# A change to a kernel

A Trainium2 kernel in raw Bass. Each change is traced through the code before it is run; then its result is given, and at the end why.

## The inputs

From the reference program:

~~~python
D_MODEL = 1024
BATCH = 1
SEQ = 256
DEPTH = 2
DEC_BATCH = 8
DEC_SEQ = 8
PAST_LEN = 2048
PAGE_SIZE = 128
N_EVEN = (DEPTH + 1) // 2
N_ODD = DEPTH // 2
RET_HEADS = 4
RET_DK = D_MODEL // 8
RET_DV = D_MODEL // 8
ML_HEADS = 4
ML_DK = D_MODEL // 8
ML_DV = D_MODEL // 8
ML_CONV = 4
HG_HEADS = 8
HG_DK = D_MODEL // 8
HG_DV = D_MODEL // 8
D_FF = 2816
N_EXPERTS = 8
TOP_K = 2
D_FF_EXPERT = 2816
RET_CHUNK = 128
ML_CHUNK = 128
HG_CHUNK = 16
ROPE_BASE = 10000.0
EPS = 1e-6
FORGET_BIAS_LO = 3.0
FORGET_BIAS_HI = 6.0
RET_W = RET_HEADS * RET_DV
ML_W = ML_HEADS * ML_DV
HG_W = HG_HEADS * HG_DV
AB_SPLITS = (RET_HEADS * RET_DK, RET_HEADS * RET_DK, RET_W, RET_W,
             ML_HEADS * ML_DK, ML_HEADS * ML_DK, ML_W, ML_W, ML_HEADS, ML_HEADS)
AB_IN = sum(AB_SPLITS)
C_SPLITS = (HG_HEADS * HG_DK, HG_HEADS * HG_DK, HG_W, HG_W)
C_IN = sum(C_SPLITS)
kernel_name = 'hybrid_retnet_mlstm_hgrn2_moe_step'
~~~

The reference program's inputs, by name, type and shape:

~~~text
x_prompt: float32 [1, 256, 1024]
x_sample: float32 [8, 8, 1024]
state_ret: float32 [1, 8, 4, 128, 128]
state_mlstm_c: float32 [1, 8, 4, 128, 128]
state_mlstm_n: float32 [1, 8, 4, 128]
state_mlstm_m: float32 [1, 8, 4]
state_conv: float32 [1, 8, 3, 1024]
state_hgrn: float32 [1, 8, 8, 128, 128]
ln_mix: float32 [2, 1024]
ln_ffn: float32 [2, 1024]
ln_final: float32 [1024]
w_in_ab: float32 [1, 1024, 4104]
b_gates_ab: float32 [1, 8]
conv_w_ab: float32 [1, 4, 1024]
conv_b_ab: float32 [1, 1024]
ret_gn: float32 [1, 512]
ml_gn: float32 [1, 512]
w_out_ab: float32 [1, 1024, 1024]
w_in_c: float32 [1, 1024, 4096]
hg_lower: float32 [2, 1024]
hg_gn: float32 [1, 1024]
w_out_c: float32 [1, 1024, 1024]
w_ffn_gate: float32 [1, 1024, 2816]
w_ffn_up: float32 [1, 1024, 2816]
w_ffn_down: float32 [1, 2816, 1024]
w_router: float32 [1, 1024, 8]
b_router: float32 [1, 8]
w_moe_gate: float32 [1, 8, 1024, 2816]
w_moe_up: float32 [1, 8, 1024, 2816]
w_moe_down: float32 [1, 8, 2816, 1024]
~~~

## The kernel

This version passes the check below. Parts that the changes do not touch are left out, as marked.

~~~python
import math
from contextlib import ExitStack
import numpy as np
import concourse.bass as bass
from concourse import mybir
F32 = mybir.dt.float32
I32 = mybir.dt.int32
F32R = mybir.dt.float32r
ALU = mybir.AluOpType
ACT = mybir.ActivationFunctionType
AX = mybir.AxisListType
P = 128
D = 1024
KD = D // P
TP = 256
NB, TS = 8, 8
SMP = NB * TS
NT = TP + SMP
BLK = [(0, 128), (128, 128), (256, 64)]
H4 = 4
HG = 8
DH = 128
FF = 2816
FT = FF // P
NE = 8
PAST = 2048
EPS = 1e-6
NCONV = 4
XW = 3 + TP + NB * (3 + TS)
CW = XW - 3
SX = 3 + TP
FC = 256
NFC = FF // FC
UNIT = 2048
DSTAGE = 2
DSPLIT = 2
NST = 3
CH = 1024
CHW = [1024, 1024, 768]
NCH = 3
NUNIT = 35
SLOT_OF = [int(s) for s in "01230123012301230123012301230120312"]
STAGE_OF = [int(s) for s in "01234560123456012345601234560123456"]
NSPLIT = 4
NSTAGE = 7
CAP = 128
NBLOCK = 3 * NE
NZERO = 12
BIG = 1024.0
GAMMA = [1.0 - 2.0 ** (-5.0 - h) for h in range(H4)]
GROUP = {"rq": 0, "rk": 1, "rv": 2, "rg": 3, "mq": 4, "mk": 5, "mv": 6, "mo": 7}
AB_STEPS = [(w.rstrip("0123456789"), int("0" + w.lstrip("abcdefghijklmnopqrstuvwxyz_"))) for w in """
    rq x0 x1 x2 x3 x4 x5 x6 x7 carry gates rk rope0 rope1 columns rv score0 score1 mq0 mq1 along weigh0 mq2 along weigh1 conv0 center0 conv1
    silu0 mq3 state0 wh wl wh state1 conv2 wl score2 conv3 silu1 mk0 mk1 silu2 wh silu3 score3 weigh2 mk2
    along weigh3 silu4 wl state2 conv4 mv0 conv5 mk3 state3 conv6 wh silu5 shift4 wh mv1 wl silu6 mv2 mv3
    conv7 center1 silu7 wl mv4 score4 mv5 mo0 weigh4 wh shift5 wl mo1 state4 score5 wh center2 wl mo2
    finish4 weigh5 finish5 center3 center4 conv_out rg0 state5 center5 var0 root0 shift6 score6 mo3 weigh6
    mix0 mix1 wh mix2 gate0 wl rg1 shift7 finish6 score7 mix3 gate1 wh state6 mix4 mix5 wl center6 weigh7
    rg2 finish7 gate2 rg3 center7 gate3 h4 h5 state7 h0 h1 h2 h3
""".split()]
# ... lines 61 to 70 stand in the diff
    turn6 gate2 gate3 state5 turn7 g6 out6 sq6 silug1 mixc0 mixc1 mixc2 mixc3 h0 h1 h2 h3 out7 sq7 gate4 gate5
    mixc4 mixc5 h4 h5 varc1 rootc1 g7 state6 silug2 gate6 gate7 mixc6 h6 mixc7 h7 wh wl state7
""".split()]
CONST = {}
_at = 0
for _name, _width in (("ident", P), ("ones", P), ("inv_d", P), ("eps", 1), ("pick", 16), ("center", P),
                      ("cos", NT), ("sin", NT), ("decay", H4 * 320), ("qdec", H4 * SMP), ("kdec", 3 * H4),
                      ("mmask", 192), ("reset", NT), ("minrow", NT), ("level", 7 * P),
                      ("bmask", NB), ("hmask", NB // 2), ("rowbase", 3 * NE), ("tri", P), ("tie", 64), ("slot", CAP)):
    CONST[_name] = (_at, _width)
    _at += _width
NCONST = _at
NFIRST = CONST["pick"][0]
PRM = {}
_at = 0
for _name, _rows in (("ln_mix", 16), ("ln_ffn", 16), ("conv_w", 32), ("conv_b", 8),
                     ("ret_gn", 4), ("ml_gn", 4), ("hg_lower", 16), ("hg_gn", 8)):
    PRM[_name] = _at
    _at += _rows
NPRM = _at
def constants():
    c = np.zeros((P, NCONST), np.float32)
    def put(name, value):
        a, w = CONST[name]
        value = np.asarray(value, np.float64).reshape(len(value), w)
        c[:len(value), a:a + w] = value.astype(np.float32)
    p = np.arange(P)
    put("ident", np.eye(P))
    put("ones", np.ones((P, P)))
    put("inv_d", np.full((P, P), 1.0 / D))
    pick = np.zeros((P, 16))
    pick[:, KD - 1] = 1.0 / DH
    put("pick", pick)
    put("center", np.eye(P) - 1.0 / DH)
    half = DH // 2
    inv = (10000.0 ** (-(np.arange(half, dtype=np.float32) / np.float32(half)).astype(np.float64))).astype(np.float32)
    pos = np.concatenate([np.arange(TP), PAST + np.tile(np.arange(TS), NB)]).astype(np.float32)
    ang = (pos[None, :] * inv[:, None]).astype(np.float32).astype(np.float64)
    put("cos", np.concatenate([np.cos(ang), np.cos(ang)]))
    put("sin", np.concatenate([np.sin(ang), -np.sin(ang)]))
    scale = DH ** -0.5
    s, t = p[:, None], np.arange(TP)[None, :]
    s8, t8 = np.arange(SMP)[:, None], np.arange(SMP)[None, :]
    same = (s8 // TS == t8 // TS) & (t8 >= s8)
    decay = np.zeros((P, H4, 320))
    qdec = np.zeros((P, H4, SMP))
    kdec = np.zeros((P, 3, H4))
    for h, g in enumerate(GAMMA):
        decay[:, h, :TP] = np.where(t >= s, g ** np.maximum(t - s, 0), 0) * scale
        decay[:SMP, h, TP:] = np.where(same, g ** np.maximum(t8 - s8, 0), 0) * scale
        qdec[:, h, :] = (g ** (np.arange(SMP) % TS + 1.0))[None, :] * scale
        kdec[:, 0, h] = g ** (TP - 1.0 - p)
        kdec[:, 1, h] = g ** (TP - 1.0 - P - p)
        kdec[:SMP, 2, h] = g ** (TS - 1.0 - np.arange(SMP) % TS)
    put("decay", decay)
    put("qdec", qdec)
    put("kdec", kdec)
    mmask = np.zeros((P, 192))
    mmask[:, :P] = np.where(p[None, :] >= s, 0, -1e30)
    mmask[:SMP, P:] = np.where(same, 0, -1e30)
    put("mmask", mmask)
    start = np.zeros(NT, bool)
    start[0] = True
    start[TP::TS] = True
    put("reset", np.tile(np.where(start, 0.0, 1.0), (P, 1)))
    put("minrow", np.tile(np.where(start, -3e38, 3e38), (P, 1)))
    level = np.zeros((P, 7, P))
    for j in range(7):
        m = 1 << j
        level[:, j, :] = (s // (2 * m) == p[None, :] // (2 * m)) & (s % (2 * m) < m) & (p[None, :] % (2 * m) >= m)
    put("level", level)
    put("bmask", (np.arange(SMP)[:, None] // TS == np.arange(NB)[None, :]))
    put("hmask", (p[:, None] // TS % (NB // 2) == np.arange(NB // 2)[None, :]))
    put("rowbase", np.tile(CAP * np.arange(NE), (P, 3)))
    put("tri", s < p[None, :])
    e = np.arange(NE)
    put("tie", np.tile((e[None, :] < e[:, None]).reshape(1, 64), (P, 1)))
    put("slot", np.tile(np.arange(CAP), (P, 1)))
    put("eps", np.full((P, 1), EPS))
    return c
def trunk_kernel(nc, A, O):
    with ExitStack() as ctx:
# ... lines 153 to 184 left out
        def spread_row(u):
            return ident[:, u:u + 1].to_broadcast([P, P])
# ... lines 187 to 199 left out
        V = region(7680, 3, D)
# ... lines 201 to 216 left out
        PH = region(23296, HG, 448)
# ... lines 218 to 244 left out
        WH = [parts(f"w_hi_{i}", at, UNIT) for i, at in enumerate(SLOT_AT)]
        WL = [parts(f"w_lo_{i}", at + UNIT, UNIT) for i, at in enumerate(SLOT_AT)]
# ... lines 247 to 255 left out
        assert NU == NUNIT == len(SLOT_OF) == len(STAGE_OF)
        turn_of = {u: p for p, u in enumerate(UNITS)}
        gate_end = {turn_of[("g", c, KD // 2 - 1)]: c for c in range(NCH)}
        up_end = {turn_of[("u", c, KD // 2 - 1)]: c for c in range(NCH)}
        gate_last, up_last = {c: p for p, c in gate_end.items()}, {c: p for p, c in up_end.items()}
        after_turn = {turn_of[("g", 1, 1)]: 0, turn_of[("d", 0, 1)]: 1, turn_of[("d", 1, 1)]: 2}
        after_spread = turn_of[("d", 1, 3)]
        def unit_size(p):
            return UNIT if UNITS[p][0] == "d" else 2 * CHW[UNITS[p][1]]
        def bank_columns(c):
            return [(g, slice(g * 512, min((g + 1) * 512, CHW[c]))) for g in range(2)]
        def distance(table, p):
            return next(d for d in range(1, NU) if table[(p - d) % NU] == table[p])
        CREDIT = max(distance(SLOT_OF, p) for p in range(NSPLIT))
        ahead = {}
        step = -1
        for n in range(NSPLIT, NU + NSPLIT):
            step = max(step, n - distance(SLOT_OF, n % NU), 0)
            ahead.setdefault(step, []).append(n)
        stage_uses = [STAGE_OF.count(s) for s in range(NSTAGE)]
        SRC = small[:, 0:24].rearrange("p (c r h) -> p c r h", c=3, r=2)
        NS0 = small[:, 24:56]
        NRAW = small[:, 56:92].rearrange("p (h n) -> p h n", n=9)
        NOUT = small[:, 92:128]
        LB = small[:, 128:136]
        OMLB = small[:, 136:144]
        LBT = small[:, 144:168].rearrange("p (a b) -> p a b", b=8)
        QE = small[:, 168:296].rearrange("p (a b) -> p a b", b=SMP)
        WPS = small[:, 296:424].rearrange("p (a b) -> p a b", b=SMP)
        rows = sb("rows", [P, 6, NT])
        I_R, B_R, SRC_R, NGM_R, MT_R, WE_R = [rows[0:H4, i, :] for i in range(6)]
        Z_R, L_R, T_R = [ROW[0:H4, i, :] for i in range(3)]
        wprow = sb("wprow", [P, SMP])
        SPO = sb("SPO", [P, 2, DH])
        ES = C("decay")[:, 0:HG * SMP].rearrange("p (h n) -> p h n", n=SMP)
        NTO = region(24624 + 0, P)[0:36]
        LGT = region(7680, NT)[0:NE]
        LG = region(7168, 3, NE)
        CMP = region(7192, 3, 64)
        CM2 = region(7384, 3, 64)
        SELM = region(7576, 3, NE)
        RANK = region(7600, 3, NE)
        ROW1 = region(7624, 3, NE)
        ROW2 = region(7648, 3, NE)
        GATE = sb("GATE", [P, 3, NE])
        AT2 = sb("AT2", [P, 3, NE])
        ROW_OF = sb("ROW_OF", [P, 2, 3])
        IDX = sb("IDX", [P, 2, 3], I32)
        GATE_OF = sb("GATE_OF", [P, 2, 3])
        SS = sb("SS", [P, 3])
        FETCH = sb("FETCH", [P, 2])
        WARM = 18
        ZERO = sb("ZERO", [P, 256])
        XD = nc.dram_tensor("expert_rows", [(NBLOCK + 1) * CAP, D], F32).ap()
        XDB = XD.rearrange("(b p) d -> p b d", p=CAP)
        XDN = XD[CAP:(NBLOCK + 1) * CAP, :].rearrange("(b p) d -> p b d", p=CAP)
        LROW, G1 = sb("LROW", [P, 3]), sb("G1", [P, 3])
        WLAST = hT.rearrange("p k n -> p (k n)")[:, 2 * KD * CAP:2 * KD * CAP + 3 * CAP].rearrange("p (i s) -> p i s", s=CAP)
        SLAST = rows[:, 0, :]
        V1 = sb("V1", [P, 3])
        GROW = 32 + H4
        WGH, WGL = parts("wgate_hi", AT_ARENA + 20472, KD, GROW), parts("wgate_lo", AT_ARENA + 20472 + KD * GROW, KD, GROW)
        RND = sb("RND", [P, 4])
        NIT = sb("NIT", [1, 2], I32)
        rsq = sb("rsq", [P, NT])
        MDEC = sb("MDEC", [P, 2, NB])
        RS = sb("RS", [P, 3])
        RTOK = sb("RTOK", [P, 3])
        HS = rows[0:KD, 0:2, :]
        XSQ = region(0, D)
        ONE = region(10240, 3, CAP)
        DST = [ring[:, i * UNIT:(i + 1) * UNIT] for i in range(DSTAGE)]
        DWH = [parts(f"dense_hi_{i}", AT_RING + (DSTAGE + 2 * i) * UNIT, UNIT) for i in range(DSPLIT)]
        DWL = [parts(f"dense_lo_{i}", AT_RING + (DSTAGE + 2 * i + 1) * UNIT, UNIT) for i in range(DSPLIT)]
        w_ab = A["w_in_ab"][0].rearrange("(k p) n -> p k n", p=P)
        w_oab = A["w_out_ab"][0].rearrange("(k p) n -> p k n", p=P)
        w_c = A["w_in_c"][0].rearrange("(k p) n -> p k n", p=P)
        w_oc = A["w_out_c"][0].rearrange("(k p) n -> p k n", p=P)
        w_fg = A["w_ffn_gate"][0].rearrange("(k p) n -> p k n", p=P)
        w_fu = A["w_ffn_up"][0].rearrange("(k p) n -> p k n", p=P)
# ... lines 336 to 345 stand in the diff
        stage_landed = [S(f"stage_landed_{s}") for s in range(NSTAGE)]
        def unit_view(n, buffers):
            kind = plan[n][0]
            w = buffers[n % len(buffers)]
            if kind == "fd":
                return w[:, 0:FT // 2 * P].rearrange("p (k n) -> p k n", n=P)
            return w[:, 0:UNIT].rearrange("p (k n) -> p k n", n=512 if kind == "ab" and plan[n][1] in WIDE else 256)
        def unit_flat(n, buffers):
            return buffers[n % len(buffers)][:, 0:FT // 2 * P if plan[n][0] == "fd" else UNIT]
        rings = {"act": (0, 4), "dve": (4, 4), "tail_act": (0, 3), "tail_dve": (3, 5)}
        filled = {kind: S(f"filled_for_{kind}") for kind in rings}
        emptied = {kind: S(f"emptied_by_{kind}") for kind in rings}
        count = {kind: 0 for kind in rings}
        user_of = {}
        ticket = {}
        unit_read = {}
        halves_used = []
        def bank_of(kind, n):
            first, size = rings[kind]
            return banks[first + n % size]
        def after_fill(eng, name):
            kind, n = ticket[name]
            eng.wait_ge(filled[kind], n + 1)
        def after_empty(eng, name):
            kind, n = ticket[name]
            eng.wait_ge(emptied[kind], n + 1)
        def halves(X, j):
            m = 1 << j
            if j >= 3:
                w = X[:, :, 0:TP]
                if j == 7:
                    return w[:, :, 0:P], w[:, :, P:TP], w[:, :, P - 1:P]
                w = w.rearrange("p h (n m) -> p h n m", m=2 * m)
                return w[:, :, :, 0:m], w[:, :, :, m:2 * m], w[:, :, :, m - 1:m]
            w = X.rearrange("p h (n m) -> p (h n) m", m=2 * m)
            return w[:, :, 0:m], w[:, :, m:2 * m], w[:, :, m - 1:m]
        block = ctx.enter_context(nc.Block())
        @block.tensor
        def _(pe):
            mm = nc.tensor.matmul
            part = {"act": "act", "dve": "dve", "tile": "act"}
            def open_bank(kind, ahead=0):
                kind = part[kind]
                n = count[kind] + ahead
                b = bank_of(kind, n)
                if b.name in user_of:
                    before, m = user_of[b.name]
                    pe.wait_ge(emptied[before], m + 1)
                return b
            def close_bank(kind, ins, name):
                kind = part[kind]
                assert name not in ticket
                n = count[kind]
                ticket[name] = (kind, n)
                user_of[bank_of(kind, n).name] = (kind, n)
                count[kind] += 1
                ins.then_inc(filled[kind], 1)
            def need_unit(*key):
                n = place[key]
                pe.wait_ge(S("dense_split"), n + 1)
                return unit_view(n, DWH), unit_view(n, DWL)
            def used_unit(key, kind, name):
                unit_read[place[key]] = (filled[ticket[name][0]], ticket[name][1] + 1)
            def product3(out, left, right, start, stop):
                mm(out, left[0], right[0], start=start, stop=False)
                mm(out, left[0], right[1], start=False, stop=False)
                return mm(out, left[1], right[0], start=False, stop=stop)
            def tile_parts(w, cols, src, kind, name, ks, ready=None):
                b = open_bank(kind)
                for k in range(ks):
                    if ready is not None:
                        pe.wait_ge(S(ready), k + 1)
                    ins = product3(b[:, 0:NT], [x[:, k, cols:cols + P] for x in w], [x[:, k, :] for x in src],
                                   k == 0, k == ks - 1)
                    if k == ks - 1:
                        close_bank(kind, ins, name)
                    yield
            def gemm_tile(*args):
                for _ in tile_parts(*args):
                    pass
# ... lines 426 to 455 left out
            def group_tiles(src, c, first):
                for half in range(2):
                    key = ("ab", c, half)
                    w = need_unit(*key)
                    for j in range(4):
                        b = open_bank("act", j if half == 0 else 0)
                        for q in range(4):
                            k = 4 * half + q
# ... lines 464 to 467 left out
                        if half == 1:
# ... lines 469 to 471 left out
                    if half == 0:
# ... lines 473 to 476 left out
            def group_tokens(src, c, tag):
                for half in range(2):
                    key = ("ab", c, half)
                    w = need_unit(*key)
                    for i, (t0, tn) in enumerate(BLK):
                        b = open_bank("dve", i if half == 0 else 0)
                        for q in range(4):
                            k = 4 * half + q
                            ins = product3(b[0:tn, :], [x[:, k, t0:t0 + tn] for x in src], [x[:, q, :] for x in w],
                                           k == 0, k == KD - 1)
                        if half == 1:
                            close_bank("dve", ins, (tag, i))
                    if half == 0:
# ... lines 490 to 494 left out
            def mean_squares(tag):
# ... lines 496 to 504 left out
                close_bank("act", ins, (tag, "ms"))
            def token_roots(tag):
# ... lines 507 to 510 left out
                close_bank("act", ins, (tag, "rt"))
# ... lines 512 to 730 left out
            def projection_out(kind, src, heads):
                out = {"oab": "mix0_h", "oc": "mix1_h"}[kind]
# ... lines 733 to 763 left out
            for m in range(KD):
                b = open_bank("dve")
                for half in range(2):
                    w = need_unit("fd", m, half)
                    for q in range(FT // 2):
                        k = FT // 2 * half + q
# ... lines 770 to 773 left out
                    if half == 0:
                        ins.then_inc(S("fd_half_used"), 1)
                        unit_read[place[("fd", m, 0)]] = (S("fd_half_used"), m + 1)
                close_bank("dve", ins, ("fd", m))
                used_unit(("fd", m, 1), "dve", ("fd", m))
# ... lines 779 to 821 left out
            for n, (name, u) in enumerate(C_STEPS):
# ... lines 823 to 839 left out
                elif name == "ms":
                    mean_squares("n2")
                elif name == "rt":
# ... lines 843 to 861 left out
            projection_out("oc", (HH_O, HL_O), "hn1")
# ... lines 863 to 920 left out
            def expert_round(it, last):
                def gate_or_up(kind, c, q):
# ... lines 923 to 930 left out
                    wh, wl = [w[SLOT_OF[p]][:, 0:unit_size(p)].rearrange("p (k n) -> p k n", n=CHW[c]) for w in (WH, WL)]
                    for j in range(2):
                        k = 2 * q + j
                        for g, at in bank_columns(c):
                            out = banks[(0 if kind == "g" else 2) + g][:, 0:at.stop - at.start]
                            ins = product3(out, (XGH[:, k, :], XGL[:, k, :]), (wh[:, j, at], wl[:, j, at]),
# ... lines 937 to 944 left out
                def down(c, r):
# ... lines 946 to 951 left out
                    wh, wl = [w[SLOT_OF[p]][:, :].rearrange("p (j n) -> p j n", n=D) for w in (WH, WL)]
                    for j in range(2):
                        ff = slice(AT_AT[c] + (2 * r + j) * P, AT_AT[c] + (2 * r + j + 1) * P)
                        for g in range(2):
                            at = slice(g * 512, (g + 1) * 512)
                            ins = product3(banks[4 + g][:, :], (ATH[:, ff], ATL[:, ff]), (wh[:, j, at], wl[:, j, at]),
# ... lines 958 to 989 left out
        def _(sp):
# ... lines 991 to 995 left out
            def load_dense(n):
                if n >= DSTAGE:
                    sp.wait_ge(S("dense_split"), n - DSTAGE + 1)
                key, c, half = plan[n]
                v = unit_view(n, DST)
                sem = dense_landed[n % DSTAGE]
                if key == "ffn":
                    at = slice(c * FC + half * P, c * FC + half * P + P)
                    sp.dma_start(v[:, :, 0:P], w_fg[:, :, at]).then_inc(sem, 16)
                    sp.dma_start(v[:, :, P:2 * P], w_fu[:, :, at]).then_inc(sem, 16)
                elif key == "fd":
                    src = w_fd[:, half * (FT // 2):(half + 1) * (FT // 2), c * P:(c + 1) * P]
                    sp.dma_start(v[:, 0:5, :], src[:, 0:5, :]).then_inc(sem, 16)
                    sp.dma_start(v[:, 5:11, :], src[:, 5:11, :]).then_inc(sem, 16)
                elif key == "ab" and c in WIDE:
                    for k in range(4 * half, 4 * half + 4, 2):
                        src = w_ab[:, k:k + 2, c * 512:(c + 1) * 512]
                        sp.dma_start(v[:, k - 4 * half:k - 4 * half + 2, :], src).then_inc(sem, 16)
                else:
                    at = slice(c * 512 + half * 256, c * 512 + (half + 1) * 256)
                    src = {"ab": w_ab, "oab": w_oab, "c": w_c, "oc": w_oc}[key][:, :, at]
                    sp.dma_start(v[:, 0:4, :], src[:, 0:4, :]).then_inc(sem, 16)
                    sp.dma_start(v[:, 4:8, :], src[:, 4:8, :]).then_inc(sem, 16)
            for n in range(NDENSE):
                load_dense(n)
                piece = n - place[("ffn", 2, 0)]
                if 0 <= piece < NZERO:
# ... lines 1023 to 1025 left out
                    sp.dma_start(flat[:, piece * size:(piece + 1) * size, :], ZERO[:, :].unsqueeze(1).to_broadcast(
# ... lines 1027 to 1058 left out
            after_fill(sp, ("oc", KD - 1))
# ... lines 1060 to 1074 left out
            gain = A["ln_final"].rearrange("(o d) -> o d", o=1).to_broadcast([P, D])
# ... lines 1076 to 1086 left out
        def _(act):
# ... lines 1088 to 1128 left out
            def root(tag):
                b = take((tag, "ms"))
# ... lines 1131 to 1244 left out
            for name, u in AB_STEPS:
# ... lines 1246 to 1263 left out
                elif name == "wh":
# ... lines 1265 to 1343 left out
            for name, u in C_STEPS:
# ... lines 1345 to 1350 left out
                elif name == "rt":
                    b = take(("n2", "rt"))
                    fn(RTOK[:, 0:2], b[:, 0:2], ACT.Copy)
                    free(fn(RTOK[0:SMP, 2:3], b[0:SMP, 2:3], ACT.Copy))
                elif name == "wh":
# ... lines 1356 to 1393 left out
            projected_out("oc", "n3")
            root("n3")
            b = take(("n3", "rt"))
            fn(RTOK[:, 0:2], b[:, 0:2], ACT.Copy)
            free(fn(RTOK[0:SMP, 2:3], b[0:SMP, 2:3], ACT.Copy))
            after_empty(act, ("n3", "rt"))
# ... lines 1400 to 1481 left out
        def _(dve):
# ... lines 1483 to 1532 left out
            def scale_of(tag):
                after_empty(dve, (tag, "ms"))
# ... lines 1535 to 1558 left out
            def gate_rows():
# ... lines 1560 to 1572 left out
                m0 = mrow[:, :].unsqueeze(2).to_broadcast([H4, NB, TS])
# ... lines 1574 to 1578 left out
                v.tensor_tensor(WE_R[:, 0:TP], SRC_R[:, 0:TP], NGM_R[:, TP - 1:TP].to_broadcast([H4, TP]), ALU.add)
                v.tensor_tensor(seq(WE_R), seq(SRC_R), seq(NGM_R)[:, :, TS - 1:TS].to_broadcast([H4, NB, TS]),
# ... lines 1581 to 1594 left out
            def rope(r):
# ... lines 1596 to 1598 left out
                wide = lambda ap, n: ap.unsqueeze(1).to_broadcast([n, H4, NT])
# ... lines 1600 to 1633 left out
            def mlstm_score(u):
# ... lines 1635 to 1647 left out
                step(v.tensor_copy(MDEC[:, u % 2, :].unsqueeze(2), wps[:, :, TS - 1:TS]))
                v.tensor_tensor(no, n0, MDEC[:, u % 2, :].unsqueeze(2), ALU.mult)
                dve.wait_ge(S("qe0"), u + 1)
                v.tensor_tensor(wps, qe, n0.to_broadcast([P, NB, TS]), ALU.mult).then_inc(S("qn"), 1)
# ... lines 1652 to 1676 left out
            def mlstm_state(u):
# ... lines 1678 to 1681 left out
                v.tensor_tensor(no, no, NRAW[:, h, 1:9].unsqueeze(2), ALU.add)
# ... lines 1683 to 1685 left out
            for name, u in AB_STEPS:
# ... lines 1687 to 1703 left out
                elif name == "wl":
                    split_dense()
                elif name == "mv":
                    half, i = u // 3, u % 3
                    tn, at = BLK[i][1], 512 + 256 * half
                    free(v.tensor_copy(V[0:tn, i, at:at + 256], take((("V", 0, 1), half, i))[0:tn, 0:256]))
# ... lines 1710 to 1758 left out
                    add_squares(tag, KD - 1)
                else:
                    v.memset(HN[SMP:P, 2, :], 0.0)
                split_dense()
                scale_of(tag)
            head_reciprocals("hn0", 1)
            for u in HEADS[1]:
                after_empty(dve, ("cen", u))
                scaled_head(OR, "hn0", u)
                mixed_low("mix0", OR, u, HL_A, u)
            split_dense()
            bound = prm[:, PRM["hg_lower"]:PRM["hg_lower"] + 16].rearrange("p (a b) -> p a b", b=8)
            step(v.tensor_tensor(LBT[:, 2, :], bound[:, 0, :], bound[:, 1, :], ALU.max))
            v.tensor_tensor(LBT[:, 0, :], bound[:, 0, :], LBT[:, 2, :], ALU.subtract)
            v.tensor_tensor(LBT[:, 1, :], bound[:, 1, :], LBT[:, 2, :], ALU.subtract).then_inc(S("lb_max"), 1)
            dve.wait_ge(S("lb_exp"), 1)
            step(v.tensor_tensor(LBT[:, 2, :], LBT[:, 0, :], LBT[:, 1, :], ALU.add))
            step(v.reciprocal(LBT[:, 2, :], LBT[:, 2, :]))
            step(v.tensor_tensor(LB, LBT[:, 1, :], LBT[:, 2, :], ALU.mult))
            step(v.tensor_scalar(OMLB, LB, -1.0, 1.0, ALU.mult, ALU.add))
            dve.wait_ge(S("stores"), 16 * 6)
            projected_out("oab", "n1", 0, U_F, HL_F, HH_F)
            for f in range(FT + 1):
                if f < FT:
                    b = take(("fg", f))
                    free(v.tensor_tensor(SG[:, f % NSG, :], b[:, 0:NT], rsq[:, :], ALU.mult))
                if f == FT // 2:
                    v.memset(PH[SMP:P, :, 384:448], 0.0)
                    for i in range(NST):
                        dve.wait_ge(S(f"state_out_{i}"), 16 * len(range(i, KD, NST)))
                if f > 0:
                    dve.wait_ge(S("ff_hi"), f)
                    v.tensor_tensor(FTL[:, f - 1, :], SG[:, (f - 1) % NSG, :], FTH[:, f - 1, :].bitcast(F32),
                                    ALU.subtract).then_inc(S("ff_ready"), 1)
                if f < FT:
                    split_dense()
                    b = take(("fu", f))
                    dve.wait_ge(S("ff_silu"), f + 1)
                    free(v.tensor_tensor(SG[:, f % NSG, :], SG[:, f % NSG, :], b[:, 0:NT], ALU.mult))
            for k in range(KD):
                split_dense()
                b = take(("fd", k))
                free(v.tensor_tensor(SG[:, k % NSG, :], b[:, 0:NT], rsq[:, :], ALU.mult))
                after_empty(dve, ("fd", k))
                v.tensor_tensor(xT[:, k, :], xT[:, k, :], SG[:, k % NSG, :], ALU.add).then_inc(S("fd_added"), 1)
                dve.wait_ge(S("fd_added"), k + 1)
                gained("n2", 8, k, U_C)
                if k > 0:
                    low("n2", k - 1, U_C, HL_C)
                if k > 1:
                    add_squares("n2", k - 1)
                if k < KD - 1:
                    split_dense()
            low("n2", KD - 1, U_C, HL_C)
            add_squares("n2", KD - 1)
            split_dense()
            scale_of("n2")
            def forget(h):
                s, i = h // 4, h % 4
                dve.wait_ge(S("f_sigmoid"), h + 1 if s == 0 else 5)
                v.tensor_scalar(LV[s][1][:, i, :], K[:, h, :], OMLB[:, h:h + 1], LB[:, h:h + 1], ALU.mult,
                                ALU.add).then_inc(S("forget"), 1)
                dve.wait_ge(S("forget"), h + 1)
                v.tensor_scalar(K[:, h, :], LV[s][1][:, i, :], -1.0, 1.0, ALU.mult, ALU.add).then_inc(S("hgrn_k"), 1)
            def of_half(X, s, j):
                return halves(X[:, 4 * s:4 * s + 4, :], j)
            def level_differences(s, j):
                ls, lt, _ = halves(LV[s][j % 2], j)
                cs, ct, ref = of_half(CUM, s, j)
                v.tensor_tensor(lt, ct, ref.to_broadcast(list(ct.shape)), ALU.subtract)
                v.tensor_tensor(ls, ref.to_broadcast(list(cs.shape)), cs, ALU.subtract).then_inc(S(f"level_diff{s}"), 1)
            def level_products(s, j):
                ls, lt, _ = halves(LV[s][j % 2], j)
                dve.wait_ge(S(f"level_exp{s}"), 8 - j)
                v.tensor_tensor(lt, lt, of_half(Q, s, j)[1], ALU.mult)
                v.tensor_tensor(ls, ls, of_half(K, s, j)[0], ALU.mult).then_inc(S(f"level_mul{s}"), 1)
            level = C("level").rearrange("p (j n) -> p j n", n=P)
            def level_scores(s, j):
                if j == 7:
                    b = take(("lv", s, j))
# ... lines 1839 to 1850 stand in the diff
                    mask = level[0:SMP, j, 0:SMP].bitcast(mybir.dt.uint32).unsqueeze(1).to_broadcast([SMP, 4, SMP])
                    free(v.copy_predicated(PH[0:SMP, 4 * s:4 * s + 4, 384:448], mask,
                                           b[0:SMP, 0:4 * SMP].rearrange("p (h n) -> p h n", n=SMP)))
            def same_scores(s):
                for h in range(4 * s, 4 * s + 4, 2):
                    b = take(("diag", h))
                    for q in range(2):
                        both = PH[:, h + q, 0:384].rearrange("p (i n) -> p i n", n=P)[:, 0:3:2, :]
                        ins = v.tensor_tensor(both, b[:, 2 * q * P:2 * (q + 1) * P].rearrange("p (i n) -> p i n", n=P),
                                              ident.unsqueeze(1).to_broadcast([P, 2, P]), ALU.mult)
                    free(ins)
                b = take(("diag", s, "s"))
                free(v.tensor_tensor(PH[0:SMP, 4 * s:4 * s + 4, 384:448],
                                     b[0:SMP, 0:4 * SMP].rearrange("p (h n) -> p h n", n=SMP),
                                     ident[0:SMP, 0:SMP].unsqueeze(1).to_broadcast([SMP, 4, SMP]), ALU.mult))
            for name, u in C_STEPS:
                if name in C_GROUP:
                    b = take(("c", name, u))
                    if name == "g" and u < 4:
                        after_fill(dve, ("lv", 0, 0))
                    dst = {"f": K, "q": Q, "g": GC}[name]
                    free(v.tensor_tensor(dst[:, u, :], b[:, 0:NT], rsq[:, :], ALU.mult))
                elif name == "wl":
                    split_dense()
                elif name == "v":
                    after_empty(dve, ("n2", "rt"))
                    c, half, i = u // 6, u // 3 % 2, u % 3
                    tn, at = BLK[i][1], 512 * c + 256 * half
                    b = take((("V", 1, c), half, i))
                    free(v.tensor_scalar(V[0:tn, i, at:at + 256], b[0:tn, 0:256], RTOK[0:tn, i:i + 1], None, ALU.mult))
                elif name == "forget":
                    forget(u)
                elif name == "scan":
                    if u == 0:
                        pad_values()
                    dve.wait_ge(S("forget_ln"), u + 1)
                    for h in range(4):
                        ins = v.tensor_tensor_scan(CUM[:, 4 * u + h, :], C("reset"), LV[u][1][:, h, :], 0.0, ALU.mult, ALU.add)
                    step(ins)
                    level_differences(u, 7)
                elif name in ("pa", "pb"):
                    s = "ab".index(name[1])
                    dve.wait_ge(S("q_silu"), 4 + s)
                    level_products(s, 7 - u)
                elif name in ("da", "db"):
                    s = "ab".index(name[1])
                    if u > 1:
                        after_fill(dve, ("lv", s, 9 - u))
                    level_differences(s, 7 - u)
                elif name in ("la", "lb"):
                    s = "ab".index(name[1])
                    if u == 0:
                        same_scores(s)
                    else:
                        level_scores(s, 8 - u)
                elif name == "end":
                    at = slice(4 * u, 4 * u + 4)
                    end = LV[u][1]
                    after_fill(dve, ("lv", u, 1))
                    v.tensor_tensor(end[:, :, 0:TP], CUM[:, at, TP - 1:TP].to_broadcast([P, 4, TP]), CUM[:, at, 0:TP],
                                    ALU.subtract)
                    cs = CUM[:, at, TP:NT].rearrange("p h (b t) -> p h b t", t=TS)
                    v.tensor_tensor(end[:, :, TP:NT].rearrange("p h (b t) -> p h b t", t=TS),
                                    cs[:, :, :, TS - 1:TS].to_broadcast([P, 4, NB, TS]), cs,
                                    ALU.subtract).then_inc(S("end_diff"), 1)
                elif name == "kend":
                    at = slice(4 * u, 4 * u + 4)
                    dve.wait_ge(S("end_exp"), 2 * u + 2)
                    v.tensor_tensor(K[:, at, :], K[:, at, :], LV[u][1][:, :, :], ALU.mult).then_inc(S("hgrn_kend"), 1)
                    v.tensor_tensor(Q[:, at, TP:NT], Q[:, at, TP:NT], ES[:, at, :], ALU.mult).then_inc(S("qe1"), 1)
                elif name == "state":
                    dec = ES[:, u, :].rearrange("p (b t) -> p b t", t=TS)[:, :, TS - 1]
                    new_states(1, u, lambda q: dec[:, q:q + 1])
                elif name == "rootc":
                    head_reciprocals("hn1", u)
                elif name == "mixc":
                    dve.wait_ge(S("gated1"), u + 1)
                    scaled_head(OH, "hn1", u)
                elif name == "h":
                    mixed_low("mix1", OH, u, HL_O, u)
# ... lines 1931 to 1937 left out
            projected_out("oc", "n3", 8, U_R)
# ... lines 1939 to 1950 left out
            for i in range(3):
                other = LG[:, i, :].unsqueeze(1).to_broadcast([P, NE, NE])
                me = LG[:, i, :].unsqueeze(2).to_broadcast([P, NE, NE])
# ... lines 1954 to 1957 left out
            step(v.tensor_tensor(CM2[:, :, :], CM2[:, :, :], C("tie").unsqueeze(1).to_broadcast([P, 3, 64]), ALU.mult))
# ... lines 1959 to 1961 left out
            v.tensor_tensor(GATE[:, :, :], LG[:, :, :], V1[:, :].unsqueeze(2).to_broadcast([P, 3, NE]),
# ... lines 1963 to 2011 left out
            step(v.tensor_tensor(GATE[:, :, :], GATE[:, :, :], V1[:, :].unsqueeze(2).to_broadcast([P, 3, NE]), ALU.mult))
            for j in range(2):
                step(v.tensor_tensor(AT2[:, :, :], RANK[:, :, :], ROW_OF[:, j, :].unsqueeze(2).to_broadcast([P, 3, NE]),
# ... lines 2015 to 2019 left out
            step(v.scalar_tensor_tensor(out=LROW[:, :], in0=RND[:, 3:4].to_broadcast([P, 3]), scalar=-float(CAP),
# ... lines 2021 to 2095 left out
        def _(pool):
# ... lines 2097 to 2116 left out
            def spread(layer, u):
                if u >= 1:
                    after_fill(pool, ("ss", layer, u - 1, 1))
                v1 = V[0:SMP, 2, u * DH:(u + 1) * DH].unsqueeze(1).to_broadcast([SMP, NB // 2, DH])
                m = C("hmask", SMP).unsqueeze(2).to_broadcast([SMP, NB // 2, DH])
                g.tensor_tensor(VX[0:SMP], v1, m, ALU.mult).then_inc(S(f"vx{layer}"), 1)
# ... lines 2123 to 2162 left out
            after_fill(pool, ("fd", KD - 1))
# ... lines 2164 to 2211 left out
    ins = {name[3:]: nc.dram_tensor(name, a.shape, F32, kind="ExternalInput").ap() for name, a in arrays.items()}
# ... lines 2213 to 2216 left out
~~~

## The check

Each version is built for the chip and then run in the instruction-level simulator with its race detector on. The run must end, and the outputs must be finite and agree with the reference within bounds. A version can fail by a data race, a semaphore race, a deadlock, NaN or inf, wrong values, a read of memory that it has not written, or a refusal by the build. The simulator fills memory that was never written with NaN and refuses most reads of bytes that still belong to an earlier tile.

## Change 1, to the kernel above

~~~diff
--- before.py
+++ after.py
@@ -61,10 +61,10 @@
 AB_HIGH = [u for name, u in AB_STEPS if name == "h"]
 C_GROUP = {"f": 2, "q": 0, "g": 6}
 C_STEPS = [(w.rstrip("0123456789"), int("0" + w.lstrip("abcdefghijklmnopqrstuvwxyz_"))) for w in """
-    f0 wh wl wh ms f1 forget0 f2 wh f3 ln0 wl forget1 forget2 forget3 q0 q1 wh wl scan0 q2 q3 f4 xa0 da1 f5 xa1
-    pa0 wh wl la0 da2 la1 pa1 xa2 wl da3 pa2 xa3 rt f6 la2 f7 wh pa3 da4 da5 xa4 la3 la4 xa5 pa4 forget4 wl da6
-    q4 forget5 sig1 pa5 forget6 la5 q5 xa6 la6 wh pa6 forget7 ln1 da7 scan1 xa7 q6 q7 wl la7 pa7 silu1 end0
-    xend0 kend0 v0 xb0 v1 pb0 wh db1 wh xb1 wl lb0 turn0 lb1 v2 la8 v3 db2 pb1 v4 wl wh xb2 wl out0 v5 v6 pb2
+    f0 wh wl wh ms f1 forget0 f2 wh f3 ln0 wl forget1 forget2 forget3 q0 q1 wh wl scan0 q2 q3 rt v0 xa0 da1 v1 xa1
+    pa0 wh wl la0 da2 la1 pa1 v2 xa2 wl da3 pa2 xa3 f4 la2 f5 wh pa3 da4 wl f6 da5 xa4 la3 f7 la4 xa5 pa4 forget4 da6
+    v3 forget5 sig1 pa5 forget6 la5 v4 xa6 la6 wh pa6 forget7 ln1 da7 scan1 xa7 v5 wl la7 pa7 end0
+    xend0 kend0 q4 xb0 q5 pb0 wh db1 wh xb1 wl lb0 turn0 lb1 q6 la8 q7 db2 pb1 silu1 wl wh xb2 wl out0 v6 pb2
     lb2 db3 state0 turn1 v7 xb3 lb3 sq0 v8 wh pb3 out1 wl v9 turn2 db4 out2 sq1 db5 xb4 lb4 state1 v10 state2
     pb4 db6 xb5 g0 lb5 turn3 sq2 xb6 wh v11 pb5 out3 wh wl pb6 sq3 lb6 wl g1 db7 xb7 g2 pb7 g3 lb7 end1 state3
     xend1 wh g4 lb8 kend1 wh wl g5 turn4 turn5 silug0 out4 sq4 gate0 out5 sq5 wl gate1 state4 varc0 rootc0
@@ -336,10 +336,12 @@
         w_fd = A["w_ffn_down"][0].rearrange("(k p) n -> p k n", p=P)
         AB_ORDER = [0, 1, 2, 4, 5, 6, 7, 3]
         WIDE = (0, 1, 2)
-        C_ORDER = [2, 0, 3, 1, 4, 5, 6, 7]
+        C_ORDER = [(2, 0), (2, 1), (0, 0), (0, 1), (4, 0), (3, 0), (3, 1), (4, 1), (1, 0), (1, 1),
+                   (5, 0), (5, 1), (6, 0), (6, 1), (7, 0), (7, 1)]
         plan = [(kind, c, half) for kind, order in (("ab", AB_ORDER), ("oab", range(2)), ("ffn", range(NFC)),
-                                                    ("fd", range(KD)), ("c", C_ORDER), ("oc", range(2)))
+                                                    ("fd", range(KD)))
                 for c in order for half in range(2)]
+        plan += [("c", *unit) for unit in C_ORDER] + [("oc", c, half) for c in range(2) for half in range(2)]
         NDENSE = len(plan)
         place = {key: n for n, key in enumerate(plan)}
         dense_landed = [S(f"dense_landed_{s}") for s in range(DSTAGE)]
@@ -1839,12 +1841,16 @@
                     free(v.tensor_copy(PH[:, 4 * s:4 * s + 4, P:TP], b[:, :].rearrange("p (h n) -> p h n", n=P)))
                     return
                 after_empty(dve, ("lv", s, j + 1) if j < 6 else ("diag", s, "s"))
-                mask = level[:, j, :].bitcast(mybir.dt.uint32).unsqueeze(1).to_broadcast([P, 2, P])
+                m = 1 << j
+                later = lambda x: x.rearrange("p i (n m) -> p i n m", m=2 * m)[:, :, :, m:2 * m]
+                mask = level[:, j, :].bitcast(mybir.dt.uint32).rearrange("p (n m) -> p n m", m=2 * m)[:, :, m:2 * m]
+                mask = mask.unsqueeze(1).to_broadcast([P, 2, P // (2 * m), m])
                 for h in range(0, 4, 2):
                     b = take(("lv", s, j, h) if h == 0 or j < 3 else ("lv", s, j))
                     for q in range(2):
                         both = PH[:, 4 * s + h + q, 0:384].rearrange("p (i n) -> p i n", n=P)[:, 0:3:2, :]
-                        ins = v.copy_predicated(both, mask, b[:, 2 * q * P:2 * (q + 1) * P].rearrange("p (i n) -> p i n", n=P))
+                        src = b[:, 2 * q * P:2 * (q + 1) * P].rearrange("p (i n) -> p i n", n=P)
+                        ins = v.copy_predicated(later(both), mask, later(src))
                     free(ins)
                 if j < 3:
                     b = take(("lv", s, j))
~~~

### Trace

1. The diff, hunk by hunk.
 - Hunk 1 reorders `C_STEPS`. `rt` and `v0`–`v5` move forward, `f4`–`f7` move a little later, `q4`–`q7` move into the fourth line, `silu1` moves from before `end0` to after `pb1`, and one `wl` moves. Touched: the PSUM rings, `V`, `Q`, `K`, and semaphores `q_silu`, `dense_split`, `filled`, `emptied`.
 - Hunk 2 makes `C_ORDER` a list of 16 (group, half) pairs and builds `plan` in two parts.
 - Hunk 3 narrows the `copy_predicated` of `level_scores` to the later half of each 2m columns, for `PH`, the mask and the bank.

2. Does the new `plan` have the right length and consumption order? The list holds 16 distinct pairs over groups 0 to 7, so "c" still has 16 units and "oc" still has 4 in order (0,0),(0,1),(1,0),(1,1). By `C_GROUP`, f starts at group 2 and q at group 0, with two heads per unit of 256 columns. V uses groups 4 and 5, with three token blocks per unit. The new steps consume f0 f1 (2,0); f2 f3 (2,1); q0 q1 (0,0); q2 q3 (0,1); v0–v2 (4,0); f4 f5 (3,0); f6 f7 (3,1); v3–v5 (4,1); q4 q5 (1,0); q6 q7 (1,1); v6–v8 (5,0). That is the list, entry for entry. `NDENSE` is unchanged at 78, and key ("c", c, half) keeps its form, so `unit_view` and `load_dense` still read it.

3. Do the splits arrive in time? The changed four lines hold 10 `wh` and 10 `wl`, before and after (4/3, 2/3, 1/1, 3/3 per line). In the fd loop DVE issues 8 + 7 + 1 = 16 splits. The old order needs unit c4 at `f4` after only three `wl`, so two units (c0, c1) must be split on entry.
 New run: `wl` gives c2 after f0, c3 after f3, c4 after q1. Then v0 reads c4. `wl` after pa0 gives c5, whose buffer was c3 (q3 done). `wl` after v2 gives c6, whose buffer was c4 (v2 already listed). `wl` after f5 gives c7 (buffer c5, f5 done). `wl` after v5 gives c8 (buffer c6, f7 done). q4 and q5 read c8. `wl` after xb1 gives c9 (buffer c7, v5 done). q6 and q7 read c9. The next two `wl` give c10 (buffer c8) and c11 (buffer c9). v6 reads c10. No split is missing at a use, and each reused buffer has its last reader listed earlier. The split order closes.

4. Is `rt` still ahead of the first `v`? DVE's `v` step does `after_empty(dve, ("n2", "rt"))`. ACT's `rt` step frees that bank after copying to `RTOK`. In the new text `rt` stands directly before `v0`. The wait orders `RTOK` before its read. What else may alias `V` at that earlier time stands in left-out lines and is not guessed.

5. Does the narrowed `copy_predicated` lose anything? The constant is `level[:, j, :] = ... & (p[None, :] % (2 * m) >= m)`, so a nonzero mask has column n with n % 2m >= m. Those are exactly the columns m:2m kept by `later`. For j = 0, m = 1, the shape is [P, 2, 64, 1] for output, mask and source. For j = 3, m = 8, it is [P, 2, 8, 8]. For j = 6, m = 64, it is [P, 2, 1, 64]; `P // (2 * m)` is 1. Dropped columns had mask 0 and were never written. The partition dimension stays dim 0 with unit row step, as the Trainium skill's SBUF page asks. The values are the same.

6. Now `silu1` and the Q heads 4–7. DVE evacuates q by `free(v.tensor_tensor(dst[:, u, :], b[:, 0:NT], rsq[:, :], ALU.mult))` at its step. The product step is `elif name in ("pa", "pb")`, with `dve.wait_ge(S("q_silu"), 4 + s)` and then `level_products(s, 7 - u)`. For `pb0`, s = 1 and j = 7: the wait is `q_silu` >= 5, and the product reads `of_half(Q, s, j)[1]`, that is Q heads 4, 5, 6 and 7, columns 128 to 255.
 New fourth line: `xend0 kend0 q4 xb0 q5 pb0 wh db1 wh xb1 wl lb0 turn0 lb1 q6 la8 q7 db2 pb1 silu1`. On DVE, pb0 comes before q6 and q7, which write Q[:, 6] and Q[:, 7]. In the old text q4–q7 and `silu1` all preceded `end0`, hence pb0.

7. Can the fifth `q_silu` come from elsewhere? The ACT handlers are left out. The thresholds 4 for s = 0 and 5 for s = 1 fit four single increments for q0–q3 and one from `silu1` for the second group; an increment per head for all eight would make 5 cover only q4 and leave the old product of heads 5–7 unguarded. So the fifth is `silu1`.
 Where does ACT reach `silu1`? After `xb1` and before `xb2`. `xb1` exponentiates the differences that DVE's `db1` writes and signals by `level_diff1`. `db1` stands after pb0 on DVE. The waits: pb0 needs `silu1`; ACT's `silu1` lies behind `xb1`; `xb1` needs `db1`; `db1` lies behind pb0. Also `silu1` on heads 4–7 needs q6 and q7, which DVE evacuates only after pb0. Both paths form a closed cycle on in-order queues; the Trainium skill says ScalarE and VectorE queues are strict FIFO.

8. Could another reading let it run on? If some other increment met 5 early, pb0 would multiply unwritten or pre-silu heads 6 and 7, which gives wrong values or a read of stale bytes. The thresholds do not support that reading, so the stop comes first.

9. Weighing. The unit order, the split timing and the half-width predicated copies hold. The moved `silu1`, together with q6 and q7 listed behind `pb0`, leaves DVE waiting for `q_silu` = 5 while ACT waits behind `xb1`. This is met on every schedule. The forecast is a hang.

Verdict before the run: it deadlocks (chance of passing: 4 in 100).

### Result

The version deadlocked.

~~~text
DeadlockException: Deadlock detected!
simulate(): machine quiescent with 11 timeline(s) still parked — deadlock:
  Core 0: ACT waits for DVE, DVE waits for ACT.
  The program has branches, so an instruction said to be still to come may never run.
  Core 0: ACT is stuck at I-7982 (Activation, kernel.py:1345): level_diff1 (Sem232) is 1 and must be >= 2. DVE I-9914 (TensorTensor, kernel.py:1831) would add 1, but comes 4 instructions after I-9910, where DVE is stuck; 6 more instructions would add to it.
  Core 0: DVE is stuck at I-9910 (EventSemaphore, just before kernel.py:1835): q_silu (Sem146) is 4 and must be >= 5. ACT I-7988 (Activation, kernel.py:1367) would add 1, but comes 5 instructions after I-7982, where ACT is stuck.
  Core 0: SP is stuck at I-6688 (DMACopy, kernel.py:1019): dense_split (Sem121) is 67 and must be >= 68. DVE I-9916 (TensorTensor, kernel.py:1513) would add 1, but comes 5 instructions after I-9910, where DVE is stuck; 10 more instructions would add to it.
  Co
~~~

## Trying a fix

Step 7 found this cycle. In the message DVE is parked before line 1835 with `q_silu` 4 of 5, ACT at line 1345 with `level_diff1` 1 of 2. `q6`, `q7` and `silu1` must precede `pb0`, and unit (1, 1) must be split before `q6`.

~~~diff
--- before.py
+++ after.py
@@ -65,5 +65,5 @@
     pa0 wh wl la0 da2 la1 pa1 v2 xa2 wl da3 pa2 xa3 f4 la2 f5 wh pa3 da4 wl f6 da5 xa4 la3 f7 la4 xa5 pa4 forget4 da6
     v3 forget5 sig1 pa5 forget6 la5 v4 xa6 la6 wh pa6 forget7 ln1 da7 scan1 xa7 v5 wl la7 pa7 end0
-    xend0 kend0 q4 xb0 q5 pb0 wh db1 wh xb1 wl lb0 turn0 lb1 q6 la8 q7 db2 pb1 silu1 wl wh xb2 wl out0 v6 pb2
+    xend0 kend0 q4 xb0 q5 wh wl q6 q7 silu1 pb0 db1 wh xb1 lb0 turn0 lb1 la8 db2 pb1 wl wh xb2 wl out0 v6 pb2
     lb2 db3 state0 turn1 v7 xb3 lb3 sq0 v8 wh pb3 out1 wl v9 turn2 db4 out2 sq1 db5 xb4 lb4 state1 v10 state2
     pb4 db6 xb5 g0 lb5 turn3 sq2 xb6 wh v11 pb5 out3 wh wl pb6 sq3 lb6 wl g1 db7 xb7 g2 pb7 g3 lb7 end1 state3
~~~

ACT reaches `silu1` after `xb0`, which needs only `scan1`, so `pb0` gets its fifth `q_silu`. The moved `wh` and `wl` split unit (1, 1) once `v5` has released its buffer; the unit order and the number of splits stay. SP's wait for 68 on `dense_split` is met by that `wl`. The risk lies in left-out handlers: a PSUM bank held across the moved q tiles, or a later fault of change 1 that the stop hid. The first is unlikely, since all engines follow one list. Chance of passing: 82 in 100.

The patched version passed the check.

The pass confirms that the cycle is gone, and the cure is real, though the patched version was not run on a chip. It gives up part of the change: `q6`, `q7` and `silu1` no longer stand behind `lb1`, but directly before `pb0`. The run tested all hunks together and proves none alone. "all engines follow one list" is too wide: SP loads by `plan`. "needs only `scan1`" guesses at ACT's left-out `xb0` handler.

## Why change 1 failed

The deciding rule is the one that step 7 takes from the Trainium skill: ScalarE and VectorE run their queues in strict FIFO order, so an increment behind a queue's head cannot release it. Before the change the same waits were safe because `q4`–`q7` and `silu1` stood before `end0`, ahead of both `pb0` and `xb1`. A chip would hang likewise, since the cycle lies in semaphores and in-order queues (not run).

The trace in hindsight. The forecast of a hang was right, and steps 6 and 7 decided it. Step 3 is false in one place: "each reused buffer has its last reader listed earlier". The first `wl` splits c2 into the buffer of c0, whose last reader `f1` is listed after it; that order also stands in the passing kernel. Its counts hold: 58 earlier units, 2 on entry and 7 `wl` before `pb0` give 67, the value in the message; the patched version has 8 `wl` there. Step 7 inferred the left-out ACT handlers from the thresholds; the message confirms the value 4 and an ACT increment after the stuck instruction. It does not show the second path through `q6` and `q7`, so the patched version, which moves them along with `silu1`, does not test that path by itself.

To carry over. When a step list read by several in-order engines is reordered, look for each wait that now stands ahead of its producer in the list, and follow what that producer's own engine must first wait for. The order hangs where that chain leads back to the waiter, as from `silu1` to `pb0`. A producer listed later does no harm by itself: the first `wl` reuses the buffer that `f1` reads, stands ahead of `f1`, and passes.
